# A change to a kernel

A Trainium2 kernel in raw Bass. Each change is traced through the code before it is run; then its result is given, and at the end why.

## The inputs

From the reference program:

~~~python
D_MODEL = 1024
BATCH = 1
SEQ = 512
DEPTH = 1
CHUNK = 64
Q_BLOCK = 128
HEAD_DIM = 64
FOX_HEADS = D_MODEL // 2 // HEAD_DIM
RWKV_HEADS = D_MODEL // 2 // HEAD_DIM
FOX_WIDTH = FOX_HEADS * HEAD_DIM
RWKV_WIDTH = RWKV_HEADS * HEAD_DIM
MIX_WIDTH = FOX_WIDTH + RWKV_WIDTH
DECAY_LORA = 64
AAA_LORA = 64
GATE_LORA = 160
D_FF = ((8 * D_MODEL // 3 + 255) // 256) * 256
NORM_EPS = 1e-6
LNX_EPS = 64e-5
FOX_COLS = 3 * FOX_WIDTH + FOX_HEADS
RWKV_COLS = 3 * RWKV_WIDTH + DECAY_LORA + AAA_LORA + GATE_LORA
W_IN_COLS = FOX_COLS + RWKV_COLS
HG_HEADS = 8
HG_DK = 128
HG_DV = 128
HG_CHUNK = 64
RET_HEADS = 4
RET_DK = 256
RET_DV = 512
RET_CHUNK = 128
ROPE_BASE = 10000.0
PEER_HEADS = 8
PEER_NKEYS = 128
PEER_N_EXPERTS = PEER_NKEYS * PEER_NKEYS
PEER_QDIM = 256
PEER_HALF = PEER_QDIM // 2
PEER_TOPK = 16
PEER_BLOCK = 128
IN_WIDTH = (2 * HG_HEADS * HG_DK + 2 * HG_HEADS * HG_DV + 2 * RET_HEADS * RET_DK
            + 2 * RET_HEADS * RET_DV + 2 * D_MODEL)
def setup_inputs(seed=0):
    out = dict(first_inputs(seed))
    for name, value in second_inputs(seed + 1).items():
        if name != "x":
            out[name + "_2"] = value
    return out
def setup_inputs(seed=0):
    import zlib
    import numpy as np
    out = dict(_drawn_inputs(seed))
    spreads = {}
    factors = {'rwkv_w_up': 8.0,
     'rwkv_ln_w': 2.92,
     'rwkv_ln_b': 2.941,
     'ffn_norm_post': 3.296,
     'norm_mix_w_2': 3.634,
     'hg_norm_w_2': 22.739,
     'norm_ffn_w_2': 29.352,
     'final_norm_w_2': 7.695}
    for name, (base, spread) in spreads.items():
        noise = np.random.default_rng([zlib.crc32(name.encode()), seed]).standard_normal(out[name].shape)
        drawn = base * np.exp(spread * noise) if base else spread * noise
        out[name] = __import__('jax').numpy.asarray(drawn.astype(out[name].dtype))
    for name, factor in factors.items():
        out[name] = (out[name] * factor).astype(out[name].dtype)
    return out
~~~

## The kernel

This version passes the check below. Parts that the changes do not touch are left out, as marked.

~~~python
from contextlib import ExitStack
import numpy as np
import concourse.bass as bass
from concourse import mybir
ALU = mybir.AluOpType
ACT = mybir.ActivationFunctionType
AX = mybir.AxisListType
F32 = mybir.dt.float32
F32R = mybir.dt.float32r
U32 = mybir.dt.uint32
P = 128
T = 512
D = 1024
KD = D // P
TT = T // P
# ... lines 16 to 18 left out
NPAIR = 4
# ... lines 20 to 34 left out
N_RW = 14
# ... lines 36 to 71 left out
        self.eng, self.sem, self.n, self.loop = eng, sem, 0, 0
# ... lines 73 to 86 left out
def build(nc, xt, par_d, cst_d, sel_d, rot_d, rmask_d, small_d, keys_d, wstream, gates_d, hidden_d, out):
    with ExitStack() as ctx:
        def sb(name, shape, dt=F32):
            return ctx.enter_context(nc.sbuf_tensor(name, shape, dt))
        def sem(name):
            return ctx.enter_context(nc.semaphore(name))
# ... lines 93 to 114 left out
        bank = [ctx.enter_context(nc.psum_tensor(f"bank{b}", [P, 512], F32)) for b in range(8)]
        stat = sb("stat", [P, 96])
        roots = sb("roots", [P, 2, TT * 8])
        lbt = sb("lbt", [P, 4, 8])
        dch = sb("dch", [P, 6, 4 * NCH])
        def tile(i):
            return arena[:, i, :]
        def cc(name):
            a, w = CCOL[name]
            return cst[:, a:a + w]
        def pp(name, i=0):
            return par[:, PCOL[name] + i:PCOL[name] + i + 1]
        def mask4(name):
            return cc(name).unsqueeze(1).to_broadcast([P, 4, 128])
# ... lines 129 to 164 left out
        scaled = sem("scaled")
        hi_ready = sem("hi_ready")
        xs_ready = sem("xs_ready")
        xg_hi, xg_ready = sem("gain_hi"), sem("gain_split")
# ... lines 169 to 174 stand in the diff
        ft_ready, ft_out, fo_ready, fo_out = sem("fox_pT_psum"), sem("fox_pT"), sem("fox_out_psum"), sem("fox_out")
        rw_inv, rw_inv_out = sem("rwkv_inverse_roots"), sem("rwkv_roots_spread")
        rw_pe, rw_act, rw_dve = sem("rwkv_products"), sem("rwkv_act"), sem("rwkv_dve")
        hg_pe, hg_act, hg_dve = sem("hg_products"), sem("hg_act"), sem("hg_dve")
# ... lines 179 to 195 left out
        TA, TB = 0, 8
        Q0, K0, VF0, VT0 = 16, 20, 24, 28
        RR, RK, RV, LAT, GL, GFT, RAW = 32, 36, 40, 44, 45, 46, 47
        DTMP = 49
        TR, TK = RR, RK
        RA, LW, RG, OF = 53, 58, 24, 62
        KKT, BON, RKR, FZ = TB, LW, 57, 53
        DT4, RT4 = (0, 1, 2, 3), 12
        EL = {1: 4, 2: 5, 3: 6, 4: 7, 5: 47, 6: 48, 7: 49}
        MA, MB, MK, MV = 16, 20, 66, 28
# ... lines 206 to 210 left out
        NORM = [(60, 65, None), (66, 68, 69), (66, 68, 16), (16, 18, 19), (16, 18, 19), (16, 18, 19), (32, 34, 35)]
# ... lines 212 to 228 left out
        RW_PE, RW_ACT, RW_DVE = 28, 18, 12
        block = ctx.enter_context(nc.Block())
        @block.sync
        def _(sp):
# ... lines 233 to 250 left out
        def _(pe):
# ... lines 252 to 314 left out
            for s in range(TT):
                pe.wait_ge(evac, N_FOX)
                for m in range(NPAIR):
                    tr = pe.transpose(bank[4 + s][:, m * P:(m + 1) * P], tile(VF0 + m)[:, s * P:(s + 1) * P], cc("ident"))
                tr.then_inc(vt_ready, 1)
# ... lines 320 to 322 left out
            for m in range(NPAIR):
                cols = slice(m * P, (m + 1) * P)
                pe.wait_ge(rw_act, 2 if m == 0 else 1 + 3 * m)
                pe.matmul(bank[0][:, :], su[0:64, 0, cols], tile(LAT)[0:64, :], start=True, stop=True).then_inc(rw_pe, 1)
                if m:
                    pe.wait_ge(rw_act, 2 + 3 * m)
                pe.matmul(bank[1][:, :], su[64:128, 0, cols], tile(LAT)[64:128, :], start=True, stop=True).then_inc(rw_pe, 1)
                pe.wait_ge(rw_act, 3 + 3 * m)
                pe.matmul(bank[2][:, :], su[:, 1, cols], tile(GL), start=True, stop=False)
                pe.matmul(bank[2][:, :], su[0:32, 2, cols], tile(GFT)[0:32, :], start=False, stop=True).then_inc(rw_pe, 1)
            def quad(ap, p, j, g):
                return ap[p * HD:(p + 1) * HD, (TT * j + g) * C:(TT * j + g + 1) * C]
            def chunks(dst, l, r):
                for j in range(2):
                    for c in range(NCH):
                        g, p = c // 2, c % 2
                        mm = pe.matmul(quad(dst, p, j, g), quad(l, p, j, g), quad(r, p, j, g), start=True, stop=True,
                                       skip_group_check=True)
                return mm
            units = [(h, t) for h in range(8) for t in range(TT)]
            def fox_scores(u):
# ... lines 344 to 347 left out
                if u < 3:
                    pe.wait_ge(vt_out, TT)
# ... lines 350 to 362 left out
            def fox_out(u):
# ... lines 364 to 366 left out
                if u == 0:
                    pe.wait_ge(rw_act, 15)
                if u < N_RW - 2:
                    rw_quarter(4 * u)
# ... lines 371 to 377 stand in the diff
                    pe.wait_ge(ft_out, u)
                for s in range(t + 1):
                    tr = pe.transpose(bt[:, s * P:(s + 1) * P], tile(PR[u % 3])[:, s * P:(s + 1) * P], cc("ident"))
                tr.then_inc(ft_ready, 1)
                if u < N_RW - 2:
# ... lines 383 to 396 left out
            def head_sums(b, m, src):
                for t in range(TT):
                    mm = pe.matmul(bank[b][:, t * 8 + 2 * m:t * 8 + 2 * m + 2], src[:, t * P:(t + 1) * P],
                                   cc("bones").rearrange("p (e d) -> p e d", e=2)[:, :, 0], start=True, stop=True,
                                   skip_group_check=True)
                return mm
            def spread(first, m, b):
                for t in range(TT):
                    mm = pe.transpose(bank[b][:, t * P:(t + 1) * P], tile(first + t)[:, m * P:(m + 1) * P], cc("ident"))
                return mm
            def rw_prepare(u):
                if u == 13:
                    for m in range(NPAIR):
                        pe.wait_ge(rw_act, 15 + m + 1)
                        head_sums(1, m, tile(DT4[m])).then_inc(rw_pe, 1)
                m = (u - 15) // 4
                if u in (15, 19, 23, 27):
                    pe.wait_ge(rw_inv, 1)
# ... lines 415 to 422 stand in the diff
            for u in range(len(units)):
                if u + 2 < len(units):
                    fox_scores(u + 2)
                if u:
                    fox_values(u - 1)
                fox_out(u)
# ... lines 429 to 437 stand in the diff
                        tr = pe.transpose(bank[j % 2][:, g * P:(g + 1) * P], tile(src + m)[:, g * P:(g + 1) * P], cc("ident"))
                    tr.then_inc(rw_pe, 1)
            for r in range(2):
# ... lines 441 to 449 stand in the diff
                        cols = slice(c * C, (c + 1) * C)
                        for k, (l, r_) in enumerate(((TB, TA), (TA, TB))):
                            for e in range(2):
                                rows = slice(e * HD, (e + 1) * HD)
                                pe.matmul(quad(bank[b0 + e], p, k, g), tile(l + m)[rows, cols], tile(r_ + m)[rows, cols],
                                          start=True, stop=True, skip_group_check=True)
                    for c in range(NCH):
                        g, p = c // 2, c % 2
                        cols = slice(c * C, (c + 1) * C)
                        for e in range(2):
                            rows = slice(e * HD, (e + 1) * HD)
                            mm = pe.matmul(quad(bank[(b0 + 2, 7 - s)[e]], p, e, g), tile(TK + m)[rows, cols],
                                           tile(TA + m)[rows, cols], start=True, stop=True, skip_group_check=True)
                    mm.then_inc(rw_pe, 1)
                for lev in range(5):
                    for s in range(2):
                        hs, b0 = HS[s], 3 * s
                        a, b = (0, 1) if lev % 2 == 0 else (1, 0)
                        pe.wait_ge(rw_dve, 8 + RW_DVE * r + 2 * lev + s + 1)
# ... lines 469 to 471 left out
                        if lev < 4:
                            mm = chunks(bank[b0 + 1], tile(hs[a]), tile(hs[2 + a]))
                        mm.then_inc(rw_pe, 1)
                    for s in range(2):
                        hs, b0 = HS[s], 3 * s
# ... lines 477 to 483 stand in the diff
                    pe.wait_ge(rw_dve, 8 + RW_DVE * r + 10 + s + 1)
                    for e in range(2):
                        for c in range(NCH):
                            g, p = c // 2, c % 2
                            mm = pe.matmul(quad(bank[b0], p, e, g), quad(tile(hs[6]), p, e, g),
                                           v4(tile(MV + m))[p * HD:(p + 1) * HD, g, e * HD:(e + 1) * HD],
                                           start=True, stop=True, skip_group_check=True)
                    mm.then_inc(rw_pe, 1)
                    for g in range(TT):
                        for e in range(2):
                            cols_h = slice(e * HD, (e + 1) * HD)
                            for p in range(2):
                                mm = pe.matmul(bank[(b0 + 1, 7 - s)[p]][cols_h, g * C:(g + 1) * C],
                                               v4(tile(MA + m))[p * HD:(p + 1) * HD, g, cols_h], quad(tile(hs[5]), p, e, g),
                                               start=True, stop=True, skip_group_check=True)
# ... lines 499 to 507 stand in the diff
                m, e = h // 2, h % 2
                rows = slice(e * HD, (e + 1) * HD)
                for k in range(2):
                    for c in range(NCH):
                        g, p = c // 2, c % 2
                        cols = slice(c * C, (c + 1) * C)
                        mm = pe.matmul(quad(bank[h % 2], p, k, g), tile((TK, TB)[k] + m)[rows, cols], tile(TR + m)[rows, cols],
                                       start=True, stop=True, skip_group_check=True)
                mm.then_inc(rw_pe, 1)
            def state_part(c, part):
                g, p = c // 2, c % 2
                trow = slice(p * HD, (p + 1) * HD)
                for h in range(8):
                    m, e = h // 2, h % 2
                    rows = slice(e * HD, (e + 1) * HD)
                    if part == "keys":
                        l, r_ = v4(tile(MK + m))[trow, g, rows], v4(tile(MV + m))[trow, g, rows]
                    elif part == "state":
                        l, r_ = cc("ident")[rows, rows], shv[rows, c, m * HD:(m + 1) * HD]
                    else:
                        l, r_ = v4(tile(MB + m))[trow, g, rows], tile(UU + g)[trow, h * HD:(h + 1) * HD]
# ... lines 529 to 533 left out
            pe.wait_ge(rw_act, base_act)
            pe.wait_ge(rw_dve, base_dve)
            state_part(0, "keys")
            for c in range(NCH):
                keep_clock(3, 1)
                trow = slice(c % 2 * HD, (c % 2 + 1) * HD)
                if c > 0:
                    pe.wait_ge(rw_dve, base_dve + 3 * c)
# ... lines 542 to 546 left out
                    mm.then_inc(rw_pe, 1)
# ... lines 548 to 552 left out
                if c < NCH - 1:
                    pe.wait_ge(rw_dve, base_dve + 3 * c + 1)
                    st.sync()
                    state_part(c, "removal").then_inc(rw_pe, 1)
            bp, bd, ba = base_pe + 22, base_dve + 23, base_act
            keep_clock(3, 2)
            pe.wait_ge(rw_dve, bd)
            def y_local(m, p, g, e, part, start):
                h, rows, trow = 2 * m + e, slice(e * HD, (e + 1) * HD), slice(p * HD, (p + 1) * HD)
                v = v4(tile(MV + m))[trow, g, rows] if part == 0 else tile(UU + g)[trow, h * HD:(h + 1) * HD]
# ... lines 563 to 568 left out
            for r in range(2):
# ... lines 570 to 583 left out
                mm.then_inc(rw_pe, 1)
            bp += 2
            for m in range(NPAIR):
                pe.wait_ge(rw_act, ba + m + 1)
                pe.matmul(bank[4 + m][:, :], cc("bmean"), tile(YY + m), start=True, stop=True).then_inc(rw_pe, 1)
            ba += 4
            def variance_sums():
                for m in range(NPAIR):
                    pe.wait_ge(rw_act, ba + m + 1)
                    head_sums(4, m, tile(GNS + m)).then_inc(rw_pe, 1)
# ... lines 594 to 613 left out
            bp, bd, ba = bp + 8, bd + 8, ba + 8
# ... lines 615 to 646 left out
            H_ = HGT
            with pe.Fori(0, HG_H) as h:
# ... lines 649 to 651 left out
                for g in range(TT):
                    tr = pe.transpose(bank[4][:, g * P:(g + 1) * P], tile(H_["I"])[:, g * P:(g + 1) * P], cc("ident"))
                tr.then_inc(hg_pe, 1)
                pe.wait_ge(hg_dve, h * 6 + 4)
                for g in range(TT):
                    tr = pe.transpose(bank[5][:, g * P:(g + 1) * P], tile(H_["KD"])[:, g * P:(g + 1) * P], cc("ident"))
                tr.then_inc(hg_pe, 1)
# ... lines 659 to 681 left out
                pe.matmul(bank[6][:, :], cc("ones"), tile(H_["SQ"]), start=True, stop=True).then_inc(hg_pe, 1)
            q += 4 * HG_H
            R_ = RTT
            with pe.Fori(0, RET_H) as h:
                for j in range(8):
                    product(q + j, [(B_RET + j, KD)], XS, h, 12, 12)
                def v_by_token(s):
# ... lines 689 to 692 left out
                    for j in range(4):
                        tr = pe.transpose(bank[4 + 3 * (s % 2)][:, j * P:(j + 1) * P], tile(R_["VF"] + j)[:, s * P:(s + 1) * P],
                                          cc("ident"))
                    tr.then_inc(rt_pe, 1)
# ... lines 697 to 715 left out
                for j in range(4):
# ... lines 717 to 720 left out
                    else:
                        pe.wait_ge(rt_act, h * 9 + 4 + j)
                        pe.matmul(bank[4][:, :], cc("ones"), tile(R_["SQ"]), start=(j == 1), stop=False).then_inc(rt_pe, 1)
# ... lines 724 to 730 left out
                pe.matmul(bank[4][:, :], cc("ones"), tile(R_["SQ"]), start=False, stop=True).then_inc(rt_pe, 1)
# ... lines 732 to 762 left out
            with pe.Fori(0, TT) as t:
# ... lines 764 to 767 left out
                for j in range(3):
                    tr = pe.transpose(bank[4][:, j * P:(j + 1) * P], pairs[:, j, :], cc("ident"))
                tr.then_inc(tk_pe, 1)
# ... lines 771 to 773 left out
            pe.sem_inc(oh_pe, NHOT)
            with pe.Fori(0, NTG // 2) as i:
                for b in range(2 * NU_GATES):
                    product(q + b, [(n + b, KD)], XS, i, 2 * NU_GATES, 2 * NU_GATES)
                    for u in (2 * b, 2 * b + 1):
                        pe.wait_ge(oh_dve, i * 16 + u + 1)
                        pe.wait_ge(oh_act, i * 16 + u + 1)
                        for j in range(4):
                            dst = bank[5 + u % 2][:, j * P:(j + 1) * P]
# ... lines 783 to 816 left out
        def _(act):
            st = Steps(act, act_s)
            def A(out_, in_, f, **kw):
                return act.activation(out_, in_, f, **kw)
# ... lines 821 to 828 left out
            def norm_square(i, k, src):
# ... lines 830 to 833 left out
                A(tile(NORM[i][0] + k % 2), src(k), ACT.Square).then_inc(sq_ready, 1)
# ... lines 835 to 837 left out
            def norm_squares(i, src, first_wait):
# ... lines 839 to 842 left out
            def xs_hi(src, wait):
                for k in range(KD):
                    wait(k)
                    A(XS[k][0], src(k), ACT.Copy).then_inc(hi_ready, 1)
            def norm_hi(i, count):
                xs_hi(lambda k: tile(NORM[i][2] + k % 2), lambda k: act.wait_ge(scaled, count + k + 1))
            def dense(n, it=0, per=0):
                r = n % RING
                act.wait_ge(loaded[r], it * (4 * per) + 16 * (n // RING + 1))
                A(ring_hi[:, r, :], ring[:, r, :], ACT.Copy).then_inc(dense_hi, 1)
            A(stat[:, 95:96], par[:, 0:1], ACT.Copy)
            act.wait_ge(loaded[0], 16)
            A(ring_hi[:, 0, :], ring[:, 0, :], ACT.Copy).then_inc(first_hi, 1)
            for k in range(KD):
                act.wait_ge(in_x[k // 2], 16)
                A(XS[k][0], xr(k), ACT.Copy, scale=pp("attn_pre", k)).then_inc(hi_ready, 1)
# ... lines 859 to 871 left out
            q = N_FOX + N_RW
            act.wait_ge(shifted, 2)
            A(tile(GFT)[0:32, :], tile(GFT)[0:32, :], ACT.Sigmoid).then_inc(rw_act, 1)
            A(tile(LAT)[0:64, :], tile(LAT)[0:64, :], ACT.Tanh).then_inc(rw_act, 1)
            for s in range(TT):
                act.wait_ge(vt_ready, s + 1)
                A(tile(VT0 + s), bank[4 + s][:, :], ACT.Copy).then_inc(vt_out, 1)
            act.wait_ge(shifted, 3)
            A(tile(GL), tile(GL), ACT.Sigmoid).then_inc(rw_act, 1)
            for m in range(NPAIR):
                act.wait_ge(rw_pe, 3 * m + 1)
                A(tile(LW + m), bank[0][:, :], ACT.Sigmoid, bias=pp("w0", m)).then_inc(rw_act, 1)
                act.wait_ge(rw_pe, 3 * m + 2)
                A(tile(RA + m), bank[1][:, :], ACT.Sigmoid, bias=pp("a0", m)).then_inc(rw_act, 1)
                act.wait_ge(rw_pe, 3 * m + 3)
                A(tile(RG + m), bank[2][:, :], ACT.Copy).then_inc(rw_act, 1)
            units = [(h, t) for h in range(8) for t in range(TT)]
# ... lines 889 to 896 left out
            def fox_copy(u):
# ... lines 898 to 902 left out
                A(tile(PT0 + u % 2)[:, 0:n], bank[6][:, 0:n], ACT.Copy).then_inc(ft_out, 1)
            def pair_copy(m):
                act.wait_ge(fo_ready, 8 * (m + 1))
                A(tile(OF + m), bank[2 + m % 2][:, :], ACT.Copy).then_inc(fo_out, 1)
            def rw_prepare(u):
                if u < N_RW:
                    dense(N_FOX + 4 + u)
                if u == 12:
                    act.wait_ge(shifted, 11)
                    for m in range(NPAIR):
                        A(tile(DT4[m]), tile(RK + m), ACT.Square, scale=pp("k_k", m)).then_inc(rw_act, 1)
# ... lines 914 to 919 stand in the diff
                        act.wait_ge(rw_dve, 2 * m)
                    act.wait_ge(cum_ready, m + 1)
                    st.go(A(tile(EL[4]), tile(EL[1]), ACT.Exp, scale=-E_HALF))
                    st.go(A(tile(EL[5]), tile(EL[1]), ACT.Exp, scale=E_HALF))
# ... lines 924 to 927 left out
            for u in range(len(units)):
                if u + 2 < len(units):
                    fox_exp(u + 2)
                if u and u % 8 == 0:
                    pair_copy(u // 8 - 1)
# ... lines 933 to 944 stand in the diff
                        A(tile(HS[s][1 if lev % 2 == 0 else 0]), bank[3 * s][:, :], ACT.Copy).then_inc(rw_act, 1)
                for s in range(2):
                    act.wait_ge(rw_pe, pb + 22 + 2 * s + 1)
                    A(tile(HS[s][7]), bank[3 * s][:, :], ACT.Copy).then_inc(rw_act, 1)
                    act.wait_ge(rw_pe, pb + 22 + 2 * s + 2)
                    for p in range(2):
                        A(tile(WT + 2 * r + s).rearrange("p (g q t) -> p g q t", q=2, t=C)[:, :, p, :],
                          bank[(3 * s + 1, 7 - s)[p]][:, 0:256].rearrange("p (g t) -> p g t", t=C), ACT.Copy).then_inc(rw_act, 1)
                for s in range(2):
                    m = 2 * r + s
                    act.wait_ge(rw_pe, pb + 26 + s + 1)
                    A(arena[:, U0:U0 + 4, m * P:(m + 1) * P].rearrange("p g (e i) -> p g e i", e=2),
# ... lines 957 to 964 stand in the diff
            bp += 2
            ba += 4
            bd = 8 + RW_DVE * 2 + 23
            for m in range(NPAIR):
                act.wait_ge(rw_dve, bd + m + 1)
                A(tile(GNS + m), tile(GND + m), ACT.Square).then_inc(rw_act, 1)
            act.wait_ge(rw_pe, bp + 8)
            A(roots[:, 0, :], bank[4][:, 0:TT * 8], ACT.Sqrt, scale=1.0 / HD, bias=pp("ln_eps")).then_inc(rw_act, 1)
            for k in range(4):
                act.wait_ge(rw_dve, bd + 4 + k + 1)
                A(XS[4 + k][0], tile(ORW + k), ACT.Copy).then_inc(hi_ready, 1)
            dense(B_WOUT + 4)
            dense(B_WOUT + 5)
            for k in range(KD):
# ... lines 979 to 987 left out
                A(tile(MO[1] + k), bank[q % NBANK][:, :], ACT.Copy).then_inc(evac, 1)
# ... lines 989 to 993 left out
            for k in range(KD):
                act.wait_ge(resid_ready, k + 1)
                A(XS[k][0], xr(k), ACT.Copy, scale=pp("ffn_pre", k)).then_inc(hi_ready, 1)
# ... lines 997 to 1011 left out
            for k in range(KD):
# ... lines 1013 to 1016 left out
                A(tile(MO[3] + k), bank[q % NBANK][:, :], ACT.Copy).then_inc(evac, 1)
# ... lines 1018 to 1022 left out
            H_ = HGT
# ... lines 1024 to 1028 left out
            with act.Fori(0, HG_H) as h:
# ... lines 1030 to 1038 left out
                for j, dst in ((1, "I"), (2, "Q")):
                    act.wait_ge(block_used, h * 4 + B_HG + j + 1)
                    A(tile(H_[dst]), bank[(q + j) % NBANK][:, :], ACT.Copy).then_inc(evac, 1)
                act.wait_ge(hg_pe, h * 6 + 1)
                A(tile(H_["IT"]), bank[4][:, :], ACT.Copy).then_inc(hg_act, 1)
                act.wait_ge(hg_pe, h * 6 + 2)
                A(tile(H_["KT"]), bank[5][:, :], ACT.Copy).then_inc(hg_act, 1)
# ... lines 1046 to 1056 left out
            R_ = RTT
            act.wait_ge(hg_dve, 6 * HG_H + 1)
            with act.Fori(0, RET_H) as h:
                for j in range(8):
# ... lines 1061 to 1063 left out
                    A(tile(R_["Q"] + j), bank[(q + j) % NBANK][:, :], ACT.Copy).then_inc(evac, 1)
                    dense(B_RET + j + 3, h, 12)
                for s in range(TT):
                    act.wait_ge(rt_pe, h * 16 + (3, 4, 7, 8)[s])
                    A(tile(R_["VT"] + s), bank[4 + 3 * (s % 2)][:, :], ACT.Copy).then_inc(rt_act, 1)
# ... lines 1069 to 1080 left out
            for k in range(24):
                if k == 9:
                    act.wait_ge(rt_dve, 12 * RET_H + 1)
                A(OHL[k][0], tile(OHG + k), ACT.Copy).then_inc(o_hi_ready, 1)
            def merged_hi(k):
                act.wait_ge(mg_dve, k + 1)
                A(XS[k][0], tile(MRG + k), ACT.Copy).then_inc(hi_ready, 1)
# ... lines 1088 to 1103 left out
            for k in range(KD):
                act.wait_ge(block_used, B_WOUT2 + k + 1)
                A(tile(WO2 + k), bank[q % NBANK][:, :], ACT.Copy).then_inc(evac, 1)
                q += 1
                act.wait_ge(resid_ready, 2 * KD + k + 1)
                A(XG[k][0], xr(k), ACT.Copy, scale=pp("ffn_norm", k)).then_inc(xg_hi, 1)
# ... lines 1110 to 1113 left out
            for k in range(2 * PEER_H - 1):
                act.wait_ge(block_used, B_PQ + k + 1)
                dense(B_PQ + k + 3)
                if k < KD:
                    act.wait_ge(scaled, KD + k + 1)
                    A(XS[k][0], tile(NORM[5][2] + k % 2), ACT.Copy).then_inc(hi_ready, 1)
            q += 2 * PEER_H
            for t in range(TT):
                for b in range(4):
                    act.wait_ge(tk_pe, 4 * t + b + 1)
                    A(tile(PST + 4 * t + b), bank[4 + b][:, :], ACT.Copy).then_inc(tk_act, 1)
# ... lines 1125 to 1131 left out
            for x in hst + gst:
                act.sem_inc(x, 16)
            with act.Fori(0, TT) as t:
# ... lines 1135 to 1141 left out
                A(arena[:, PTT:PTT + 3, bass.ds(t * P, P)], bank[4][:, 0:384].rearrange("p (j t) -> p j t", j=3),
                  ACT.Copy).then_inc(tk_act, 1)
            j0 = NU_ROUTE * TT
            q += j0
            def expert_hi(n, it=0, per=0):
                r = n % RING
                act.wait_ge(loaded[r], it * (4 * per) + 16 * (n // RING + 1))
                A(ring_hi[:, r, :], ring[:, r, :], ACT.Copy).then_inc(u_hi, 1)
            act.wait_ge(tk_act, 20)
            act.sem_inc(oh_act, 2)
            act.sem_inc(u_hi, LEAD)
            with act.Fori(0, NTG // 2) as i:
                for hb in range(2):
# ... lines 1155 to 1157 left out
                    for b in range(NU_GATES):
# ... lines 1159 to 1161 left out
                        for u in (2 * b, 2 * b + 1):
                            act.wait_ge(oh_pe, i * 16 + (8 * hb + u + 1 + NHOT))
                            A(by_token[:, 4 * u:4 * u + 4, :], v4(bank[5 + u % 2][:, :]), ACT.Copy).then_inc(oh_act, 1)
# ... lines 1165 to 1179 left out
            def gated_hi(g, j, it=0):
                act.wait_ge(ex_prod, it * 2 * JG + g * JG + j + 1)
                A(GW[g % 2][j][0], tile(HV + 8 * (g % 2) + j), ACT.Copy).then_inc(ex_hi, 1)
# ... lines 1183 to 1223 left out
        def _(pool):
# ... lines 1225 to 1237 left out
        def _(ve):
            st = Steps(ve, dve_s)
            TSM, TTN, STT, CP = ve.tensor_scalar, ve.tensor_tensor, ve.scalar_tensor_tensor, ve.tensor_copy
            def xs_lo(u, src, k, done=None):
                ve.wait_ge(hi_ready, KD * u + k + 1)
                TTN(XS[k][1], src(k), XS[k][0].bitcast(F32), ALU.subtract).then_inc(xs_ready, 1)
# ... lines 1244 to 1247 left out
            def norm_add(i, gain, src):
                norm_root(i)
                st.go(STT(src(0), src(0), pp(gain, 0), tile(NORM[i][1]), ALU.mult, ALU.mult))
                for k in range(KD):
# ... lines 1252 to 1254 left out
                    TTN(xr(k), xr(k), src(k), ALU.add).then_inc(resid_ready, 1)
            def norm_scale(i, gain, u, count):
                norm_root(i)
                dst = lambda k: tile(NORM[i][2] + k % 2)
                for k in range(KD + 1):
                    if k < KD:
                        if k >= 2:
                            ve.wait_ge(xs_ready, KD * u + k - 1)
                        STT(dst(k), xr(k), pp(gain, k), tile(NORM[i][1]), ALU.mult, ALU.mult).then_inc(scaled, 1)
# ... lines 1264 to 1338 left out
            def inverse_roots(first):
                st(ve.reciprocal(roots[:, 1, :], roots[:, 0, :]))
                CP(arena[:, first:first + TT, :].rearrange("p t (h d) -> p (t h) d", h=8),
                   roots[:, 1, :].unsqueeze(2).to_broadcast([P, TT * 8, HD])).then_inc(rw_inv, 1)
            def rw_prepare(u):
                if 1 <= u <= N_RW - 2:
                    shift(N_FOX + 1 + u, 2 + u)
                if u < N_RW:
                    dense(N_FOX + 4 + u)
                if u == 14:
                    ve.wait_ge(rw_act, 20)
                    st(TSM(roots[:, 0, :], roots[:, 0, :], 1e-12, None, ALU.max))
                    inverse_roots(RT4)
                if u in (13, 19, 23, 27):
# ... lines 1353 to 1355 left out
                    st(ve.tensor_tensor_scan(tile(EL[3]), cc("reset"), tile(LW + m), 0.0, ALU.mult, ALU.add))
# ... lines 1357 to 1360 left out
                if not 0 <= m < NPAIR:
                    return
                R, K, V, kk, a = tile(RR + m), tile(RK + m), tile(RV + m), tile(KKT + m), tile(RA + m)
                if u % 4 == 0:
# ... lines 1365 to 1368 left out
                    STT(tile(RKR), R, pp("r_k", m), K, ALU.mult, ALU.mult).then_inc(rw_dve, 1)
                if u % 4 == 1:
                    ve.wait_ge(rw_dve, 2 * m + 1)
                    ve.wait_ge(exp_ready, m + 1)
                    st.go(STT(tile(TA + m), kk, -1.0, tile(EL[6]), ALU.mult, ALU.mult))
                    st.go(TTN(tile(TR + m), R, tile(EL[4]), ALU.mult))
                    st(TTN(tile(TK + m), K, tile(EL[5]), ALU.mult))
                if u % 4 == 2:
                    st(TTN(kk, kk, a, ALU.mult))
                    st.go(TTN(tile(TB + m), kk, tile(EL[5]), ALU.mult))
                    st(CP(dch[:, 1, m * NCH:(m + 1) * NCH], ch(tile(EL[4]))[:, :, C - 1]))
                    ve.wait_ge(rw_pe, 16 + m + 1)
                    TTN(tile(BON + m), bank[1][:, :], V, ALU.mult).then_inc(rw_dve, 1)
# ... lines 1382 to 1387 left out
                if u + 1 < len(units):
                    fox_norm(u + 1)
                rw_prepare(u)
            ve.wait_ge(rw_dve, 8)
# ... lines 1392 to 1409 stand in the diff
                                  bank[b0 + e][:, :].rearrange("p (k g t) -> p k g t", k=2, t=C), both, ALU.mult))
                    for e in range(2):
                        half = slice(e * 256, (e + 1) * 256)
                        st.go(TTN(tile(hs[6])[:, half].rearrange("p (g t) -> p g t", t=C),
                                  bank[(b0 + 2, 7 - s)[e]][:, half].rearrange("p (g t) -> p g t", t=C),
                                  mask8("strict_T", 0)[:, 0:TT, :], ALU.mult))
                    st.sync()
                    TTN(ch(tile(hs[4])), ch(tile(hs[2])), mask8("strict_T", 1), ALU.add).then_inc(rw_dve, 1)
                for lev in range(5):
                    a, b = (0, 1) if lev % 2 == 0 else (1, 0)
                    for s in range(2) if lev < 4 else ():
                        hs, b0 = HS[s], 3 * s
                        ve.wait_ge(rw_pe, pb + 2 + 4 * lev + s + 1)
                        st.go(CP(tile(hs[2 + b]), bank[b0 + 1][:, :]))
                    for s in range(2):
                        hs, b0 = HS[s], 3 * s
# ... lines 1426 to 1439 stand in the diff
                    for e in range(2):
                        eh = lambda ap: ap[trow, :].rearrange("p (m e i) -> p m e i", m=4, e=2)[:, :, e, :]
                        ins = TTN(eh(tile(UU + g)), bank[6 - e][trow, 0:256].rearrange("p (m i) -> p m i", m=4),
                                  eh(tile(U0 + g)), ALU.add)
                        if e == 0:
                            st.go(ins)
                        else:
                            ins.then_inc(rw_dve, 1)
                ve.wait_ge(rw_pe, bp + 3 * c + 1)
                TTN(ch(tile(MS[c])), ch(bank[c % 2][:, :]), mask8("strict", 1), ALU.mult).then_inc(rw_dve, 1)
                if c < NCH - 1:
                    ve.wait_ge(rw_pe, bp + 3 * c + 2)
                    s3 = lambda ap: ap.rearrange("p (m i) -> p m i", m=4)
                    TTN(s3(shv[:, c + 1, :]), s3(bank[SBANK[c % 2]][:, 0:256]), dv(2)[:, :, c:c + 1].to_broadcast([P, 4, HD]),
                        ALU.mult).then_inc(rw_dve, 1)
            bp, bd = bp + 22 + 2, bd + 23
            for k in range(4):
                xs_lo(1, lambda k: tile(OF + k), k)
# ... lines 1458 to 1464 stand in the diff
            st.sync()
            for m in range(NPAIR):
                ve.wait_ge(rw_dve, bd + m + 1)
                st.go(TTN(tile(YY + m), tile(GND + m), tile(RG + m), ALU.mult))
            ve.wait_ge(rw_act, ba + 5)
            st(ve.reciprocal(roots[:, 1, :], roots[:, 0, :]))
            for m in range(NPAIR):
                CP(arena[:, GNR:GNR + TT, m * P:(m + 1) * P].rearrange("p t (e d) -> p t e d", e=2),
                   roots[:, 1, :].rearrange("p (t h) -> p t h", h=8)[:, :, 2 * m:2 * m + 2].unsqueeze(3).to_broadcast([P, TT, 2, HD])
                   ).then_inc(rw_inv, 1)
            for m in range(NPAIR):
                ve.wait_ge(rw_inv_out, NPAIR + m + 1)
                st(TTN(tile(YY + m), tile(YY + m), bank[4 + m][:, :], ALU.mult))
                TTN(tile(ORW + m), tile(YY + m), tile(BON + m), ALU.add).then_inc(rw_dve, 1)
# ... lines 1479 to 1505 left out
            ve.sem_inc(ffn_pair, 2)
            q = N_FOX + N_RW + KD
# ... lines 1508 to 1546 left out
            H_ = HGT
            with ve.Fori(0, HG_H) as h:
# ... lines 1549 to 1568 left out
                for c in range(NCH - 1):
                    kv = bank[4 + c % 2][:, (c // 2) * P:(c // 2 + 1) * P]
                    src = kv
                    if c:
                        st(TTN(tile(H_["X"])[:, 0:P], kv, H_["S"](c), ALU.add))
                        src = tile(H_["X"])[:, 0:P]
# ... lines 1575 to 1591 left out
            R_ = RTT
            ve.wait_ge(in_rot, 32)
            ve.sem_inc(rt_dve, 1)
            with ve.Fori(0, RET_H) as h:
                st.enter(h, 13, RET_H)
                cos, sin = tile(R_["COS"]), tile(R_["COS"] + 1)
                for k, (src, dst) in enumerate((("Q", "QR"), ("K", "KR"))):
# ... lines 1599 to 1606 left out
                    TTN(tile(R_[dst]), tile(R_["T"]), tile(R_["T"] + 1), ALU.subtract).then_inc(rt_dve, 1)
                    TTN(tile(R_[dst] + 1), tile(R_["T"] + 2), tile(R_["T"] + 3), ALU.add).then_inc(rt_dve, 1)
# ... lines 1609 to 1874 left out
~~~

## The check

Each version is built for the chip and then run in the instruction-level simulator with its race detector on. The run must end, and the outputs must be finite and agree with the reference within bounds. A version can fail by a data race, a semaphore race, a deadlock, NaN or inf, wrong values, a read of memory that it has not written, or a refusal by the build. The simulator fills memory that was never written with NaN and refuses most reads of bytes that still belong to an earlier tile.

## Change 1, to the kernel above

~~~diff
--- before.py
+++ after.py
@@ -169,6 +169,7 @@
         o_hi_ready, o_ready = sem("branch_hi"), sem("branch_split")
         resid_ready = sem("resid_ready")
         shifted = sem("shifted")
+        tok_ready, tok_out = sem("rwkv_by_token_psum"), sem("rwkv_by_token")
         ffn_pair, ffn_silu, root_arg = sem("ffn_pair"), sem("ffn_gate_activated"), sem("root_argument")
         fc_ready, vt_ready, vt_out = sem("fox_cum_ready"), sem("fox_vt_psum"), sem("fox_v_tokens")
         fs_ready, fmax, fexp, fnorm = sem("fox_scores"), sem("fox_max"), sem("fox_exp"), sem("fox_probs")
@@ -371,7 +372,7 @@
                     rw_quarter(4 * u + 1)
                 if u == N_RW - 2:
                     ready(B_WOUT)
-                if u > N_RW - 2 and u % 8:
+                if u > N_RW - 2 and u % 8 and u not in (19, 20, 23, 27, 28):
                     keep_clock(2 + (m + 1) % 2, 1)
                 pe.wait_ge(fnorm, u + 1)
                 if u:
@@ -415,8 +416,18 @@
                     if m:
                         pe.wait_ge(rw_dve, 2 * m - 1)
                     spread(RT4, m, 0).then_inc(rw_inv_out, 1)
+                if u in (19, 20, 23, 24, 27, 28):
+                    i, g0 = (u - 19) % 4, (u - 19) // 4
+                    pe.wait_ge(rw_dve, 2 * g0 + 2)
+                    if 2 * g0 + i:
+                        pe.wait_ge(tok_out, 2 * g0 + i)
+                    for g in range(TT):
+                        tr = pe.transpose(bank[1][:, g * P:(g + 1) * P], tile((TA, TB)[i] + g0)[:, g * P:(g + 1) * P], cc("ident"))
+                    tr.then_inc(tok_ready, 1)
                 if u in (17, 21, 25, 29):
                     pe.wait_ge(rw_dve, 2 * m + 1)
+                    if m:
+                        pe.wait_ge(tok_out, 2 * m)
                     pe.matmul(bank[1][:, :], cc("bones"), tile(RKR), start=True, stop=True).then_inc(rw_pe, 1)
             fox_scores(0)
             fox_scores(1)
@@ -429,9 +440,9 @@
                 rw_prepare(u)
             fox_values(len(units) - 1)
             pe.wait_ge(rw_dve, 8)
-            for i, (src, _) in enumerate(((TA, MA), (TB, MB), (TK, MK), (RV, MV))):
-                for m in range(NPAIR):
-                    j = 4 * i + m
+            pe.wait_ge(tok_out, 2 * (NPAIR - 1))
+            late = [(TA, 3), (TB, 3)] + [(TK, m) for m in range(NPAIR)] + [(RV, m) for m in range(NPAIR)]
+            for j, (src, m) in enumerate(late):
                     if j >= 2:
                         pe.wait_ge(rw_act, 20 + j - 1)
                     for g in range(TT):
@@ -441,9 +452,9 @@
                 for s in range(2):
                     m, b0 = 2 * r + s, 3 * s
                     if r == 0:
-                        pe.wait_ge(rw_act, 36)
+                        pe.wait_ge(rw_act, 30)
                     else:
-                        pe.wait_ge(rw_act, 36 + RW_ACT - 1 + s)
+                        pe.wait_ge(rw_act, 30 + RW_ACT - 1 + s)
                         pe.wait_ge(rw_dve, 8 + RW_DVE)
                     for c in range(NCH):
                         g, p = c // 2, c % 2
@@ -477,7 +488,7 @@
                         a, b = (0, 1) if lev % 2 == 0 else (1, 0)
                         if s == 0:
                             keep_clock(7, 1)
-                        pe.wait_ge(rw_act, 36 + RW_ACT * r + 2 * lev + s + 1)
+                        pe.wait_ge(rw_act, 30 + RW_ACT * r + 2 * lev + s + 1)
                         chunks(bank[b0 + 2], tile(hs[b]), tile(hs[4 + a])).then_inc(rw_pe, 1)
                 for s in range(2):
                     m, hs, b0 = 2 * r + s, HS[s], 3 * s
@@ -499,9 +510,9 @@
                     mm.then_inc(rw_pe, 1)
                 for s in range(2):
                     hs, b0 = HS[s], 3 * s
-                    pe.wait_ge(rw_act, 36 + RW_ACT * r + 10 + 3 * s + 1)
+                    pe.wait_ge(rw_act, 30 + RW_ACT * r + 10 + 3 * s + 1)
                     chunks(bank[b0 + 2], tile(hs[5]), tile(hs[7])).then_inc(rw_pe, 1)
-            base_pe, base_act, base_dve = 36 + RW_PE * 2, 36 + RW_ACT * 2, 8 + RW_DVE * 2
+            base_pe, base_act, base_dve = 30 + RW_PE * 2, 30 + RW_ACT * 2, 8 + RW_DVE * 2
             shv = arena[:, SH:SH + 4, :].rearrange("p a b -> p (a b)").rearrange("p (c n) -> p c n", c=NCH)
             SBANK = (7, 4)
             def head_scores(h):
@@ -914,6 +925,10 @@
                 if u == 13:
                     act.wait_ge(rw_pe, 16)
                     A(roots[:, 0, :], bank[1][:, 0:TT * 8], ACT.Sqrt).then_inc(rw_act, 1)
+                if u in (20, 21, 24, 25, 28, 29):
+                    i, g0 = (u - 20) % 4, (u - 20) // 4
+                    act.wait_ge(tok_ready, 2 * g0 + i + 1)
+                    A(tile((MA, MB)[i] + g0), bank[1][:, :], ACT.Copy).then_inc(tok_out, 1)
                 if u in (14, 20, 24, 28):
                     m = (u - 14) // 4
                     if m:
@@ -933,12 +948,12 @@
                 fox_copy(u)
                 rw_prepare(u)
             pair_copy(NPAIR - 1)
-            for i, dst in enumerate((MA, MB, MK, MV)):
-                for m in range(NPAIR):
-                    act.wait_ge(rw_pe, 20 + 4 * i + m + 1)
-                    A(tile(dst + m), bank[(4 * i + m) % 2][:, :], ACT.Copy).then_inc(rw_act, 1)
+            late = [(MA, 3), (MB, 3)] + [(MK, m) for m in range(NPAIR)] + [(MV, m) for m in range(NPAIR)]
+            for j, (dst, m) in enumerate(late):
+                act.wait_ge(rw_pe, 20 + j + 1)
+                A(tile(dst + m), bank[j % 2][:, :], ACT.Copy).then_inc(rw_act, 1)
             for r in range(2):
-                pb = 36 + RW_PE * r
+                pb = 30 + RW_PE * r
                 for lev in range(5):
                     for s in range(2):
                         act.wait_ge(rw_pe, pb + 2 + 4 * lev + s + 1)
@@ -957,8 +972,8 @@
                       bank[3 * s + 2][:, :].rearrange("p (e g i) -> p g e i", e=2, g=4), ACT.Copy).then_inc(rw_act, 1)
             for k in range(4):
                 A(XS[k][0], tile(OF + k), ACT.Copy).then_inc(hi_ready, 1)
-            bp = 36 + RW_PE * 2 + 22
-            ba = 36 + RW_ACT * 2
+            bp = 30 + RW_PE * 2 + 22
+            ba = 30 + RW_ACT * 2
             for m in range(NPAIR):
                 act.wait_ge(rw_pe, bp + m // 2 + 1)
                 A(tile(YY + m), bank[4 + m][:, :], ACT.Copy).then_inc(rw_act, 1)
@@ -1392,18 +1407,18 @@
             ve.wait_ge(fo_out, NPAIR)
             dv = lambda i: dch[:, i, :].rearrange("p (m c) -> p m c", c=NCH)
             st(TTN(dv(2)[:, :, 0:NCH - 1], dv(1)[:, :, 0:NCH - 1], dv(0)[:, :, 1:NCH], ALU.mult))
-            ve.wait_ge(rw_act, 36)
+            ve.wait_ge(rw_act, 30)
             def mask8(name, half):
                 return cc(name)[:, half * C:(half + 1) * C].unsqueeze(1).to_broadcast([P, NCH, C])
             both = cst[:, CCOL["strict_T"][0]:CCOL["strict_T"][0] + 256].rearrange("p (k n) -> p k n", k=2)[:, :, 0:C].unsqueeze(2
                 ).to_broadcast([P, 2, TT, C])
             for r in range(2):
-                pb = 36 + RW_PE * r
+                pb = 30 + RW_PE * r
                 for s in range(2):
                     hs, b0 = HS[s], 3 * s
                     ve.wait_ge(rw_pe, pb + s + 1)
                     if r:
-                        ve.wait_ge(rw_act, 36 + RW_ACT - 1 + s)
+                        ve.wait_ge(rw_act, 30 + RW_ACT - 1 + s)
                     for e in range(2):
                         half = slice(e * 256, (e + 1) * 256)
                         st.go(TTN(arena[:, hs[2]:hs[0] + 1:hs[0] - hs[2], half].rearrange("p k (g t) -> p k g t", t=C),
@@ -1426,14 +1441,14 @@
                         ve.wait_ge(rw_pe, pb + 2 + 4 * lev + 2 + s + 1)
                         ve.wait_ge(rw_dve, 8 + RW_DVE * r + 2 * lev + s + 1)
                         TTN(tile(hs[4 + b]), bank[b0 + 2][:, :], tile(hs[4 + a]), ALU.add).then_inc(rw_dve, 1)
-            bp, bd = 36 + RW_PE * 2, 8 + RW_DVE * 2
+            bp, bd = 30 + RW_PE * 2, 8 + RW_DVE * 2
             shv = arena[:, SH:SH + 4, :].rearrange("p a b -> p (a b)").rearrange("p (c n) -> p c n", c=NCH)
             SBANK = (7, 4)
             for c in range(NCH):
                 g, p = c // 2, c % 2
                 trow = slice(p * HD, (p + 1) * HD)
                 if c == 0:
-                    ve.wait_ge(rw_act, 36 + RW_ACT * 2)
+                    ve.wait_ge(rw_act, 30 + RW_ACT * 2)
                     CP(tile(UU + g)[trow, :], tile(U0 + g)[trow, :]).then_inc(rw_dve, 1)
                 else:
                     ve.wait_ge(rw_pe, bp + 3 * c)
@@ -1458,7 +1473,7 @@
             for m in range(NPAIR):
                 st(STT(tile(BON + m), tile(BON + m), pp("ln_b", m), tile(RG + m), ALU.add, ALU.mult))
                 st.go(TSM(tile(RG + m), tile(RG + m), pp("ln_w", m), None, ALU.mult))
-            ba = 36 + RW_ACT * 2 + 4
+            ba = 30 + RW_ACT * 2 + 4
             for m in range(NPAIR):
                 ve.wait_ge(rw_pe, bp + m + 1)
                 TTN(tile(GND + m), tile(YY + m), bank[4 + m][:, :], ALU.subtract).then_inc(rw_dve, 1)
~~~

### Trace

1. Hunks in order.
 - Two semaphores appear: `tok_ready`, `tok_out`.
 - PE `fox_out`: `keep_clock` is skipped at u = 19, 20, 23, 27, 28.
 - PE `rw_prepare`: transposes of `TA+g0` / `TB+g0` into bank 1 at u = 19, 20, 23, 24, 27, 28, plus a `tok_out` wait before the `bones` matmul.
 - PE tail: ten late transposes instead of sixteen, into banks 0/1, after `tok_out >= 6`.
 - PE chunk loops and `base_*`: 36 becomes 30.
 - ACT `rw_prepare`: copies of bank 1 into `MA+g0` / `MB+g0` at u = 20, 21, 24, 25, 28, 29, incrementing `tok_out`.
 - ACT tail: ten copies, with `pb`, `bp`, `ba` based on 30.
 - DVE: waits and bases go from 36 to 30.

2. Indices. PE u=19 gives (u-19)%4=0, g0=0; 20 gives i=1, g0=0; 23 gives 0,1; 24 gives 1,1; 27 gives 0,2; 28 gives 1,2. ACT u=20, 21, 24, 25, 28, 29 with base 20 gives the same six pairs in the same order. `tok_ready` reaches 2*g0+i+1 = 1..6, and ACT waits for exactly those. The late list has (TA,3), (TB,3), four TK and four RV, and ACT's has (MA,3), (MB,3), four MK and four MV in the same order. Sixteen tiles are covered once each.

3. Is TA/TB final when PE transposes it? DVE writes `TA+m` at u%4==1 with `st.go`, followed by the blocking `st(TTN(tile(TK + m)...))`. `TB+m` is also `KKT+m`. It is scaled by `a` with `st(...)`, then written with `st.go(TTN(tile(TB + m), kk, ...))`, then comes `st(CP(dch...))`, then `TTN(tile(BON + m), bank[1]...).then_inc(rw_dve, 1)`. The body of `Steps` is mostly left out. Its use in `st(ve.reciprocal(...))` directly before a dependent `CP` shows that `st(x)` waits for the issued count, which includes the earlier `go`. The BON increment therefore comes after TB has landed. For m=0 that increment makes `rw_dve` 2 (RKR made it 1), and PE waits for 2*g0+2 = 2; then 4 and 6. Later groups write only higher m, and the printed `EL` tiles are 4 to 7 and 47 to 49. `TA+0..2` and `TB+0..2` (tiles 0-2, 8-10) stay still.

4. Is destination tile 16 or 20 still in use? `MA` is 16 and `MB` is 20, the same as `Q0` and `K0`. Fox units are u = 4h+t, and head pair m covers units 8m to 8m+7, as `fo_ready, 8 * (m + 1)` confirms. ACT writes 16 and 20 at u=20, 21, when PE has issued scores through unit 22 or 23; pair 0 ended at unit 7. At u=24, 25 tiles 17 and 21 belong to pair 1, which ended at unit 15. At u=28, 29 tiles 18 and 22 belong to pair 2, which ended at unit 23. The scores code is partly left out, so the tile per pair is inferred from the widths (4 tiles, 8 heads of 64). Is PE's earlier read ordered before ACT's write? ACT waits on `tok_ready`, posted by a later PE transpose. The Trainium skill's page on TensorE states that matmuls start and complete in program order, so the older score matmuls are finished. Tiles 19 and 23, of the live pair 3, are left to the late list, after all scores.

5. Bank 1 by hand.
 - u=17: `bones` matmul m=0, `rw_pe` 17.
 - DVE u=18 reads bank 1 after `rw_pe >= 17`, `rw_dve` 2.
 - PE u=19: waits 2, writes bank 1, `tok_ready` 1.
 - ACT u=20 copies, `tok_out` 1.
 - PE u=20: waits `tok_out >= 1`, overwrites, `tok_ready` 2.
 - ACT u=21 copies, `tok_out` 2.
 - PE u=21: m=(21-15)//4=1, waits `rw_dve >= 3` and `tok_out >= 2`, writes, `rw_pe` 18.
 - DVE u=22 reads, `rw_dve` 4.
 - PE u=23: waits `rw_dve >= 4` and `tok_out >= 2`.
 - PE u=24: `tok_out >= 3`; u=25: m=2, `tok_out >= 4`.
 - PE u=27: `rw_dve >= 6` and `tok_out >= 4`; u=28: `tok_out >= 5`; u=29: m=3, `tok_out >= 6`.

 PE write, ACT read and DVE read never overlap on bank 1, which the Trainium skill's PSUM page would make a collision even for two readers. The `spread` uses bank 0. Bank choices in the left-out scores lines cannot be seen, but bank 1 already held RWKV products through these units.

6. Accumulation bits: the `bones` matmul has `start=True` and each transpose is a full overwrite, so no stale sum enters bank 1.

7. Is there a cycle through PE waiting on ACT within the same u? PE `rw_prepare(20)` needs ACT `rw_prepare(20)`. Ahead of it ACT has `fox_exp(22)` and `fox_copy(20)`. Scores 22 are issued at the top of PE iteration 20, and the probability transposes in `fox_out(20)` also come before `rw_prepare(20)`. ACT then needs `tok_ready` 1, from PE u=19, which needs `rw_dve` 2 from DVE u=18, which needs `rw_pe` 17 from PE u=17. The chain runs backwards.

8. PE `rw_prepare(21)` needs ACT u=21. ACT needs scores 23 (top of PE 21), its DVE maximum, `fox_copy(21)` and `tok_ready` 2 (PE 20). Could DVE be stuck before that maximum? DVE u=20 needs the root spread for m=1, issued in PE u=19 ahead of the new transposes. DVE u=21's `exp_ready >= 2` comes from ACT u=20, whose exp follows the token copy already shown to be reachable. DVE u=22 waits for `rw_pe` 18, from PE u=21. The placement of the DVE maximum is left out, but a place in DVE u=21, two units ahead, works. The triples 23/24/25 and 27/28/29 repeat this with one pair more; the last is ACT u=29, needing `tok_ready` 6 from PE u=28. No cycle.

9. Late phase. PE waits `rw_dve >= 8` (last BON read of bank 1, and bank 0's last spread consumed before it) and `tok_out >= 6`. j=0 takes bank 0, j=1 bank 1. For j>=2 it waits `rw_act >= 20 + j - 1`: at j=2 that is 21, the copy of j=0; at j=9, 28, the copy of j=7, same bank. ACT waits `rw_pe >= 20 + j + 1`, 21 to 30. The deeper body indentation after the single `for` is consistent and legal Python.

10. Counts. `rw_pe` before the tail: 12 + 4 + 4 = 20, plus 10 is 30. `rw_act`: 3 + 12 + 4 + 1 = 20, plus 10 is 30. The new copies increment `tok_out` and the new transposes `tok_ready`, so neither disturbs these. Per round ACT adds 10 + 6 + 2 = 18 = `RW_ACT`, unchanged. In round 1, PE and DVE wait `30 + RW_ACT - 1 + s` = 47, 48, the two U0 copies. Bases are 30+56 for `rw_pe` and 30+36 for `rw_act` on PE, ACT and DVE; `rw_dve` keeps base 8.

11. Does DVE's `rw_act >= 30` cover the early MA/MB copies? ACT issues them ahead of its tail copies in strict FIFO, and the PE late transposes also follow `tok_out >= 6`. PE reads MA (`v4(tile(MA + m))`) only much later, so all three early pairs have been observed complete. No printed instruction writes tiles 16-18 or 20-22 between. The sync and pool bodies are left out; a stale 36 there cannot be judged.

12. Skipping `keep_clock` removes only filler matmuls into bank 2 or 3; no printed wait counts them. Two more semaphores are small. The ACT copy from PSUM and the fp32 transpose use operand forms legal for those engines.

13. Weighing: the riskiest new access is ACT's write of `MA+g0` / `MB+g0` over the Fox Q/K tiles while attention is running. It closes on `act.wait_ge(tok_ready, 2 * g0 + i + 1)` together with the pair having retired. The bank 1 rotation closes on the `tok_out` and `rw_dve` waits. No fault was found; the remaining doubt is in left-out lines. The forecast is a pass.

Verdict before the run: it passes the check (chance of passing: 88 in 100).

### Result

The version passed the check. It also gave the right result on a Trainium2 chip.

## Why change 1 passed

A near version failed with a semaphore race:

~~~text
SemaphoreRace: Activation (I-9300) waits for semaphore $163 rwkv_products >= 29, which can be met by PE (I-1506) (incremented it to 29) and also by PE (I-1512) (incremented it to 36): on hardware the wait may pass after either.
~~~

From that version to this one (the hunks that bear on the fault; 8 others are left out):

~~~diff
--- before.py
+++ after.py
@@ -449,12 +449,11 @@
                         tr = pe.transpose(bank[j % 2][:, g * P:(g + 1) * P], tile(src + m)[:, g * P:(g + 1) * P], cc("ident"))
                     tr.then_inc(rw_pe, 1)
-            pe.sem_inc(rw_pe, 6)
             for r in range(2):
                 for s in range(2):
                     m, b0 = 2 * r + s, 3 * s
                     if r == 0:
-                        pe.wait_ge(rw_act, 36)
+                        pe.wait_ge(rw_act, 30)
                     else:
-                        pe.wait_ge(rw_act, 36 + RW_ACT - 1 + s)
+                        pe.wait_ge(rw_act, 30 + RW_ACT - 1 + s)
                         pe.wait_ge(rw_dve, 8 + RW_DVE)
                     for c in range(NCH):
@@ -954,7 +953,6 @@
                 act.wait_ge(rw_pe, 20 + j + 1)
                 A(tile(dst + m), bank[j % 2][:, :], ACT.Copy).then_inc(rw_act, 1)
-            act.sem_inc(rw_act, 6)
             for r in range(2):
-                pb = 36 + RW_PE * r
+                pb = 30 + RW_PE * r
                 for lev in range(5):
                     for s in range(2):
~~~

The riskiest part is the count. Ten late transposes replace sixteen, so `rw_pe` stops at 20 + 10 = 30 and every later threshold must drop by six. This version lowers them: `pb = 30 + RW_PE * r`, `pe.wait_ge(rw_act, 30)`, `ve.wait_ge(rw_act, 30)`.

The near version kept 36 and filled the gap with `pe.sem_inc(rw_pe, 6)`. ACT's `act.wait_ge(rw_pe, 20 + j + 1)` at j = 8 asks for 29. The message says I-1506 (to 29) and I-1512 (to 36) can both meet it; I-1512 is that `sem_inc`: the late transposes end at 30, and 30 + 6 = 36. PE reaches the `sem_inc` only after its j = 9 wait `rw_act >= 28`, so `rw_pe` is then at least 28. If the six land while the j = 8 transposes are still in flight, the count goes from 28 to 34 and passes 29, and the copy could read bank 0 too soon (not run).

The deciding rule is from the message; the Trainium skill's PSUM page explains it: a sequencer increment waits only for dispatch of earlier instructions, not completion. Here every late `rw_pe` increment sits on a transpose, and those complete in order. `act.sem_inc(rw_act, 6)` has the same form, though no message names it.

The early copies use their own `tok_ready` and `tok_out`, whose waits rotate bank 1.

The trace in hindsight. The forecast was right. Step 10 decided it, recounting 20 + 10 = 30 on both semaphores and the bases 30 + 56 and 30 + 36; step 5 closed the bank 1 rotation. Step 3 infers `Steps` from its use, step 4 infers the Q/K tile of each pair, step 8 takes unseen DVE and ACT placements, and step 12 takes `keep_clock` as filler. Step 11 left open a stale 36 in the unprinted bodies; the simulator run meets none, and the chip's result was right as well. The trace did not discuss why lowering the thresholds is safer than padding the count.

To carry over. When a change removes increments from a counting semaphore, recount and lower every later threshold on all engines. If a standalone `sem_inc` pads the count instead, check whether it can meet a wait meant for an engine instruction still in flight.
